# A change to a kernel

A Trainium2 kernel in raw Bass. Each change is traced through the code before it is run; then its result is given, and at the end why.

## The inputs

From the reference program:

~~~python
D_MODEL = 1024
BATCH = 1
SEQ = 512
DEPTH = 2
D_FF = 4 * D_MODEL
NORM_EPS = 1e-6
N_EVEN = (DEPTH + 1) // 2
N_ODD = DEPTH // 2
GDN_HEADS = 8
GDN_HEAD_DIM = 64
GDN_WIDTH = GDN_HEADS * GDN_HEAD_DIM
GDN_CONV = 4
GDN_CHUNK = 64
SC_WIDTH = D_MODEL - GDN_WIDTH
SC_CONV = 3
EVEN_IN = 4 * GDN_WIDTH + 2 * GDN_HEADS + 3 * SC_WIDTH
NSA_HEADS = 16
NSA_HEAD_DIM = D_MODEL // NSA_HEADS
NSA_KV_GROUPS = 4
NSA_HPG = NSA_HEADS // NSA_KV_GROUPS
NSA_KV_WIDTH = NSA_KV_GROUPS * NSA_HEAD_DIM
CMP_BLOCK = 32
CMP_STRIDE = 16
CMP_HIDDEN = 256
SEL_BLOCK = 64
N_SELECT = 16
WINDOW = 512
Q_BLOCK = 128
ODD_IN = NSA_HEADS * NSA_HEAD_DIM + 6 * NSA_KV_WIDTH + 3 * NSA_HEADS
ROPE_THETA = 500000.0
ROPE_DIM = NSA_HEAD_DIM // 4
N_HEADS = D_MODEL // 128
QK_NOPE_DIM = 64
QK_ROPE_DIM = 32
QK_HEAD_DIM = QK_NOPE_DIM + QK_ROPE_DIM
V_HEAD_DIM = 64
ATTN_WIDTH = N_HEADS * V_HEAD_DIM
Q_LORA_RANK = D_MODEL // 4
KV_LORA_RANK = D_MODEL // 4
ROPE_THETA_2 = 10000.0
N_BRANCHES = 2
def setup_inputs(seed=0):
    out = dict(first_inputs(seed))
    for name, value in second_inputs(seed + 1).items():
        if name != "x":
            out[name + "_2"] = value
    return out
def setup_inputs(seed=0):
    import zlib
    import numpy as np
    out = dict(_drawn_inputs(seed))
    spreads = {}
    factors = {'mix_norm': 4.146,
     'mlp_norm': 5.125,
     'final_norm': 5.281,
     'ev_o_norm': 8.0,
     'od_cmp_pos': 3.553,
     'norm_g_2': 4.035,
     'q_latent_g_2': 8.0,
     'kv_latent_g_2': 8.0,
     'w_uq_2': 3.502,
     'q_head_g_2': 8.0,
     'k_head_g_2': 8.0,
     'b_merge_2': 7.545}
    for name, (base, spread) in spreads.items():
        noise = np.random.default_rng([zlib.crc32(name.encode()), seed]).standard_normal(out[name].shape)
        drawn = base * np.exp(spread * noise) if base else spread * noise
        out[name] = jnp.asarray(drawn.astype(out[name].dtype))
    for name, factor in factors.items():
        out[name] = (out[name] * factor).astype(out[name].dtype)
    return out
~~~

## The kernel

This version passes the check below. Parts that the changes do not touch are left out, as marked.

~~~python
import numpy as np
from concourse import mybir
F32 = mybir.dt.float32
F32R = mybir.dt.float32r
BF16 = mybir.dt.bfloat16
ACT = mybir.ActivationFunctionType
ALU = mybir.AluOpType
AX = mybir.AxisListType.X
P = 128
T = 512
D = 1024
KT = D // P
NT = T // P
FF_PARTS = 4
RING = 3
TILES = 8
# ... lines 17 to 20 left out
N_CMP = T // 16
KC_ROW = (T + 16) // 2
MLA_H, MLA_QK, MLA_NOPE, MLA_ROPE = 8, 96, 64, 32
FG = 4
FK = T // 2 // P
ROPE_SWAP = np.roll(np.arange(MLA_ROPE), MLA_ROPE // 2)
# ... lines 27 to 32 left out
def columns(widths):
    at, out = 0, {}
# ... lines 35 to 43 left out
PARAMS, PARAMS_N = columns([
# ... lines 45 to 48 left out
def rope_rows(theta, rot, base, width):
    f4 = np.float32
    half = rot // 2
    inv = (f4(theta) ** (-np.arange(half, dtype=f4) / f4(half))).astype(f4)
    ang = np.arange(T, dtype=f4)[None, :] * inv[:, None]
    cos, sin, part = np.ones((P, T), f4), np.zeros((P, T), f4), np.zeros((P, P), f4)
# ... lines 55 to 63 left out
def constant_arrays():
# ... lines 65 to 70 left out
    phase0 = np.concatenate([
        (i // 64 == j // 64).astype(f4), (j <= i).astype(f4), np.where(i >= j, f4(0), f4(NEG)),
        pair_row.reshape(P, -1)], 1)
    cos, sin, rot = rope_rows(500000.0, NSA_D // 4, 0, NSA_D)
    t = np.arange(T).reshape(NT, P).T[:, :, None]
    c = np.arange(N_CMP)[None, None, :]
    cmp_mask = np.where((c * 16 + 31 <= t) & (c < N_CMP - 1), f4(0), f4(NEG)).reshape(P, -1)
    phase1 = np.concatenate([np.where(i <= j, f4(0), f4(NEG)), cmp_mask, rot, cos, sin], 1)
    cos, sin, _ = rope_rows(10000.0, MLA_ROPE, MLA_NOPE, P)
    half = MLA_ROPE // 2
    cos[MLA_QK:MLA_QK + half], cos[MLA_QK + half:] = -sin[MLA_NOPE:MLA_NOPE + half], sin[MLA_NOPE + half:MLA_QK]
    ang = 2 * np.pi * (np.arange(P)[:, None] * np.arange(P)[None, :] % P) / P
    norm = 1.0 / np.sqrt(T * P)
    phase2 = np.concatenate([np.cos(ang) * norm, -np.sin(ang) * norm, cos, (i // 64 == j // 64).astype(f4)], 1)
    out = [common, phase0, phase1, phase2]
    return [np.ascontiguousarray(a.astype(f4)) for a in out]
def stream_of(inp):
    blocks = []
    def pad(w, cols):
        return np.pad(w, ((0, 0), (0, cols - w.shape[1])))
    def add(tiles):
        tiles = list(tiles)
        assert len(tiles) % TILES == 0
        for n in range(0, len(tiles), TILES):
            blocks.append(np.concatenate(tiles[n:n + TILES], 1))
    def out_major(w):
# ... lines 97 to 102 stand in the diff
            add(out_major(up[:, q * D:(q + 1) * D]))
            add(out_major(down[q * D:(q + 1) * D]))
# ... lines 105 to 111 stand in the diff
        for first in (2064 + 512, 2064 + 1024, 2064):
            add(out_major(w[:, first + m * P:first + (m + 1) * P]))
    w = inp["ev_w_out"][0]
    add(out_major(w[512:]))
    add(out_major(w[:512]))
    mlp(0)
    w = inp["od_w_in"][0]
# ... lines 119 to 125 stand in the diff
    add(out_major(inp["od_w_out"][0][order]))
    mlp(1)
    ang = 2 * np.pi * (np.arange(T)[:, None] * np.arange(T)[None, :] % T) / T
    dft_even, dft_odd = np.cos(ang).astype(np.float32), np.sin(ang).astype(np.float32)
    dft_odd[0] = dft_even[T // 2]
# ... lines 131 to 139 stand in the diff
        add(out_major(np.concatenate([uq, uq[:, :, MLA_NOPE + ROPE_SWAP]], 2).reshape(256, MLA_H * P)))
        add(in_major(ukv[:, :, 1].reshape(256, 512)))
        add(out_major(za))
        add(out_major(zf))
        add(b for k in range(FK) for part in (dft_even, dft_odd) for b in in_major(part[k * P:(k + 1) * P]))
        pa, pf = out_major(inp["w_attn_proj_2"][l]), out_major(inp["w_fourier_proj_2"][l])
        for m in range(KT):
            add(out_major(ga[:, m * P:(m + 1) * P]))
            add(out_major(gf[:, m * P:(m + 1) * P]))
            add(pa[4 * m:4 * m + 4] + pf[4 * m:4 * m + 4])
        add(out_major(inp["w_out_2"][l]))
    return np.ascontiguousarray(np.stack(blocks))
def parameter_array(inp):
    out = np.zeros((P, PARAMS_N), np.float32)
    def put(name, a, n=0):
        at = PARAMS[name][0] + n
        out[:a.shape[0], at:at + a.shape[1]] = a
    def tiles(v):
        return v.reshape(-1, P).T
# ... lines 159 to 163 left out
    put("conv", inp["ev_qkv_conv"][0].reshape(4, 12, P).transpose(2, 1, 0).reshape(P, 48))
    put("sc_conv", inp["ev_sc_conv"][0].reshape(3, 4, P).transpose(2, 1, 0).reshape(P, 12))
# ... lines 166 to 187 left out
AB_ROWS = 40
# ... lines 189 to 213 left out
    if key[0] in ("kk1", "kk2", "qk"):
        return [(key[0], 2 * key[1] + s) for s in range(2)]
    if key[0] in ("y5", "d5"):
# ... lines 217 to 221 left out
def plan_core():
    block, bank, split, beside, early = {}, {}, {}, {}, set()
    uses, fills, turn, at = [0] * 8, [0] * 8, [0, 0], 0
# ... lines 225 to 227 left out
        take(key, b, key in early or pool == 1 and key[0] not in ("lat", "hs2", "kpe"))
    def take(key, b, announced=True):
# ... lines 230 to 235 left out
    def gemm(keys, blocks, pool=0, apart=False):
        nonlocal at
        if apart:
            early.update(keys[:-1])
        for key in keys:
            block[key] = (at, at + blocks - 1)
            use(key, pool)
        at += blocks
# ... lines 244 to 246 left out
        for key in keys:
# ... lines 248 to 310 left out
        for key in keys:
# ... lines 312 to 320 left out
    for l in range(LAYERS2):
# ... lines 322 to 326 left out
        for which in (1, 0):
# ... lines 328 to 349 left out
        gemm([("f", l, g) for g in range(FG)], FK)
        splits(*[("of", l, g) for g in range(FG)])
        for m in range(KT):
            each("ga", l, m, n=1)
            each("gf", l, m, n=1)
            gemm([("ya2", l, m), ("yf2", l, m)], 1, apart=True)
            splits(("m", l, m))
        each("out2", l, n=KT)
    return block, bank, split, beside, early, at
class Core:
    pass
def place(nc, c):
    at = (nc.sbuf_base + 63) // 64 * 64
    top = nc.sbuf_usable_end
    def put(name, shape, offset, dtype=F32):
        size = (4 * int(np.prod(shape[1:])) + 31) // 32 * 32
        assert offset + size <= top, (name, offset + size - top)
# ... lines 367 to 374 stand in the diff
    c.tiny, at = put("tiny", [P, 64], at)
    c.norm, at = put("norm", [P, 2, T], at)
    at_rstd = at
    c.XT, _ = put("XT", [P, 2, T], at)
    c.rstd, at = put("rstd", [P, 2, T], at)
    c.sq, at = put("sq", [P, 2, T], at)
    at = (at + 63) // 64 * 64
    phase = at
    at += 4 * PHASE_N
    at = (at + 63) // 64 * 64
# ... lines 385 to 388 left out
    h, a, local = tail, tail + 32768, at
    c.h_hi, _ = put("h_hi", [P, KT, T], h, F32R)
    c.h_lo, _ = put("h_lo", [P, KT, T], h + 16384, F32R)
# ... lines 392 to 415 left out
    c.e_row, o = put("e_row", [P, T], o)
# ... lines 417 to 421 left out
    c.S, o = put("S", [P, 4, P], h)
# ... lines 423 to 432 left out
    c.gate_row, o = put("gate_row", [P, T], o)
    c.gate, o = put("gate", [P, NT, 48], o)
# ... lines 435 to 466 left out
    c.head_t, _ = put("head_t", [P, 2, T], a + 16384)
# ... lines 468 to 476 left out
    c.kpe, _ = put("kpe", [P, T], a + 8192 + 4096)
# ... lines 478 to 481 left out
def add_semaphores(nc, ctx, c):
    def sem(name):
        return ctx.enter_context(nc.semaphore(name))
    c.raw_loaded = [sem(f"raw_loaded_{i}") for i in range(RING)]
# ... lines 486 to 495 left out
    c.w_lo_ready = sem("w_lo_ready")
    c.block_used = sem("block_used")
# ... lines 498 to 500 left out
    c.vector_step = sem("vector_step")
# ... lines 502 to 511 left out
    c.gate_ready = sem("gate_ready")
# ... lines 513 to 550 left out
def program_tensor(pe, nc, c, block, bank, split, beside, early):
    mm = nc.tensor.matmul
    ident, ones = c.common[:, 0:P], c.common[:, P:2 * P]
    sums = [0]
    def claim(key):
        b, n, _ = bank[key]
        if n:
            pe.wait_ge(c.bank_read[b], n)
        return c.psum[b]
    def claim_pair(key):
# ... lines 561 to 565 left out
        return c.pairs[b // 2]
    def fill(key):
        return c.bank_filled[bank[key][0]]
    def read(key):
        b, n, _ = bank[key]
        pe.wait_ge(c.bank_read[b], n + 1)
    def three(out, w_hi, w_lo, x_hi, x_lo, first, last):
        mm(out, w_hi, x_lo, start=first, stop=False)
        mm(out, w_lo, x_hi, start=False, stop=False)
        return mm(out, w_hi, x_hi, start=False, stop=last)
    def gemm(key, x_hi, x_lo, tile0=0, needs=None, cols=T, view=None, beside=None):
        out = claim(key)[:, 0:cols]
        if view:
            out = view(out)
        for k in range(len(x_hi)):
            b, t = block[key][0] + (tile0 + k) // TILES, (tile0 + k) % TILES
            if k == 0 or t == 0:
                pe.wait_ge(c.w_lo_ready, b + 1)
            if needs:
                needs(k)
            w = slice(t * P, t * P + P)
            ins = three(out, c.w_hi[:, b % RING, w], c.w_lo[:, b % RING, w], x_hi[k], x_lo[k],
                        k == 0, k == len(x_hi) - 1)
            if t == TILES - 1:
                ins.then_inc(c.block_used, 1)
            elif key in early and k == len(x_hi) - 1:
# ... lines 592 to 597 stand in the diff
        for k in range(n_in):
            b, half = first + k // 2, k % 2
            if half == 0:
                pe.wait_ge(c.w_lo_ready, b + 1)
            if needs:
                needs(k)
            w = slice(half * T, half * T + T)
            for tt in range(NT):
                t = slice(tt * P, tt * P + P)
                ins = three(outs[tt][:, :], x_hi[:, k, t], x_lo[:, k, t], c.w_hi[:, b % RING, w], c.w_lo[:, b % RING, w],
                            k == 0, k == n_in - 1)
            if half:
                ins.then_inc(c.block_used, 1)
            if beside:
                beside(k)
    def sum_squares(key, over, n=1, rows=P):
        out = claim(key)
        for k in range(n):
            i = sums[0]
            pe.wait_ge(c.sq_ready, i + 1)
            mm(out[0:rows, :], over, c.sq[0:rows, i % 2, :], start=k == 0, stop=k == n - 1).then_inc(c.sq_used, 1)
            sums[0] += 1
    def norm_sum(n):
        i = NORMS.index(n)
        out = claim(("ssq", n))
        pe.wait_ge(c.norm_sum, (i + 1) * (KT - 1))
        mm(out[:, :], ones, c.norm[:, i % 2, :], start=True, stop=True).then_inc(fill(("ssq", n)), 1)
    def tiles(t, n=KT, first=0):
        return [t[:, first + k, :] for k in range(n)]
    def parted(*key, first=0):
        return lambda k: pe.wait_ge(c.split_lo, split[(*key, first + k)] + 1)
    h_hi, h_lo = tiles(c.h_hi), tiles(c.h_lo)
    a_hi, a_lo = tiles(c.a_hi), tiles(c.a_lo)
    def mlp(layer):
        n = 2 * layer + 1
        for q in range(FF_PARTS):
            for m in range(KT):
                gemm(("up", layer, q, m), h_hi, h_lo, needs=parted("h", n) if q == m == 0 else None)
                if q == m == 0:
# ... lines 637 to 643 stand in the diff
    pe.wait_ge(c.phase0_loaded, 16)
    chunks = [slice(ch * P, ch * P + P) for ch in range(NT)]
    pair = [slice(64 * s, 64 * s + 64) for s in range(2)]
    low, high = pair
    AT = [(c.AT0, c.AT1)[h // 4][:, h % 4, :] for h in range(GDN_H)]
    def gates(key):
        out = claim(key)
        if key[0] == "gT":
            pe.wait_ge(c.g_ready, 1)
            for ch in range(NT):
                ins = nc.tensor.transpose(out[:, AB_ROWS * ch:AB_ROWS * ch + AB_ROWS], c.ab_row[0:AB_ROWS, chunks[ch]],
                                          ident[0:AB_ROWS, 0:AB_ROWS])
        elif key[0] == "gc":
            read(("gT",))
            ins = mm(out[:, 0:32], k0["triu"], c.tok[:, 0, :], start=True, stop=True)
        elif key[0] == "gl":
            read(("gc",))
            ins = mm(out[:, 0:32], ident[:, P - 1:P].to_broadcast([P, P]), c.tok[:, 2, :], start=True, stop=True)
# ... lines 662 to 664 left out
        elif key[0] == "gcb":
# ... lines 666 to 668 left out
            mm(out[:, :], ident[0:8, h:h + 1].to_broadcast([8, P]), c.gc_row[0:8, :], start=True, stop=False)
# ... lines 670 to 773 left out
        gemm(tile, h_hi, h_lo, beside=beside_tile(t))
# ... lines 775 to 801 left out
    for ch in range(1, NT):
# ... lines 803 to 806 left out
        out = claim(("ws", ch))
        for p in range(4):
            ins = mm(out[:, p * P:p * P + P], c.wT[:, p, t], c.S[:, p, :], start=True, stop=True)
        ins.then_inc(fill(("ws", ch)), 1)
        out = claim(("o", ch))
        for p in range(4):
            mm(out[:, p * P:p * P + P], c.S[:, p, :], c.qkv[:, p, t], start=p == 0, stop=False, skip_group_check=True)
# ... lines 814 to 818 left out
        step_out(ch)
    short_half(NT)
    sum_squares(("on", NT - 1), k0["blk64"])
    for m in range(NT + 1, KT):
        short_half(m)
    def solved(k):
        pe.wait_ge(c.split_lo, split[("ya", NT - 1)] + 1)
# ... lines 826 to 832 stand in the diff
            gemm((name, i), h_hi, h_lo)
    for kv in range(2):
        parted("kc", kv)(1)
        for m in range(2):
            rows = [[t[:, kv, :, pp:pp + 8 * (N_CMP - 1) + 1:8] for pp in range(16)] for t in (c.kc_hi, c.kc_lo)]
            gemm(("cmp1", kv, m), rows[0], rows[1], cols=5 * N_CMP,
                 view=lambda o: o.rearrange("p (g c) -> p g c", g=5))
    out = claim(("rcol",))
    pe.wait_ge(c.norm_ready, NORMS.index(2) + 1)
    for tt in range(NT):
        ins = mm(out[:, tt:tt + 1], c.norm[0:1, NORMS.index(2) % 2, tt * P:tt * P + P], ones[0:1, 0:1], start=True, stop=True)
    ins.then_inc(fill(("rcol",)), 1)
    out = claim(("gateT",))
    pe.wait_ge(c.gate_ready, 1)
    for tt in range(NT):
        ins = nc.tensor.transpose(out[:, 48 * tt:48 * tt + 48], c.gate_row[0:48, tt * P:tt * P + P], ident[0:48, 0:48])
    ins.then_inc(fill(("gateT",)), 1)
    gemm(("ks", 0), h_hi, h_lo)
    pa = {n: c.params[:, a:a + w] for n, (a, w) in PARAMS.items()}
    out = claim(("kcb",))
    read(("cmp1", 0, 0))
    read(("cmp1", 0, 1))
    for k in range(2):
        ins = mm(out[:, 0:P], pa["cmp_k_w2"][:, k * P:k * P + P], c.hid_k[:, k, :], start=k == 0, stop=k == 1)
# ... lines 857 to 874 left out
    def partners(i):
# ... lines 876 to 878 left out
        mm(out[:, :], k1["rot"], src, start=True, stop=True).then_inc(fill(("rope", i)), 1)
# ... lines 880 to 906 left out
    for i in range(len(NSA_ITEMS) + 3):
# ... lines 908 to 923 left out
        if i >= 3:
            n = i - 3
            j, qt, br = NSA_ITEMS[n]
            if qt == br == 0:
                outs[j] = claim(("o1", j))
                for s, o_rows in enumerate(halves_of):
                    r = slice(32 * ((2 * j + s) % 4), 32 * ((2 * j + s) % 4) + 32)
                    mm(outs[j][o_rows, :], c.vcb[r, 2 * (j // 4) + s, :], c.pcT[r, j // 2, :], start=True, stop=False)
            read(("t1", n))
            for kt in range(qt + 1):
                for s, o_rows in enumerate(halves_of):
                    v0 = br * 256 + (2 * (j // 4) + s) * 64
                    ins = mm(outs[j][o_rows, qt * P:qt * P + P], c.v[:, kt, v0:v0 + 64], c.probT[:, n % 4, s, kt * P:kt * P + P],
                             start=False, stop=br == 1 and kt == qt == NT - 1)
            if br == 1 and qt == NT - 1:
                ins.then_inc(c.attn_out, 1)
    for m in range(KT):
        gemm(("out", 1, m), a_hi, a_lo, needs=(lambda k: read(("o1", k))) if m == 0 else None)
    mlp(1)
    k2 = {n: c.phase2[:, a:a + w] for n, (a, w) in PHASE2.items()}
# ... lines 944 to 949 stand in the diff
                if l == 0 and name == "cq" and i == 1:
                    norm_sum(4)
                if name == "uf" and i == 1:
                    for which in (1, 0):
                        sum_squares(("lat", l, which), ones, 2)
        rope_rows_in = slice(MLA_NOPE, MLA_QK)
        out = claim(("hs2", l, "rope"))
        pe.wait_ge(c.sq_ready, sums[0] + 1)
        mm(out[:, :], ones[rope_rows_in, :], c.sq[rope_rows_in, sums[0] % 2, :], start=True, stop=True).then_inc(c.sq_used, 1)
        sums[0] += 1
        cn_hi, cn_lo = tiles(c.cn_hi, 4), tiles(c.cn_lo, 4)
        for i in range(4):
            gemm(("kn", l, i), cn_hi[2:4], cn_lo[2:4], tile0=2 * i, needs=parted("cn", l, first=2) if i == 0 else None)
        if l == 0:
            pe.wait_ge(c.phase2_loaded, 16)
        for h in range(MLA_H):
            gemm(("uq", l, h), cn_hi[0:2], cn_lo[0:2], tile0=2 * (h % 4), needs=parted("cn", l) if h == 0 else None)
# ... lines 967 to 969 left out
        for z in range(8):
            gemm((("za", "zf")[z // 4], l, z % 4), h_hi, h_lo)
            for h in {1: range(4), 3: range(4, 8)}.get(z, ()):
                sum_squares(("hs2", l, "q", h), ones[0:MLA_QK, 0:MLA_QK], rows=MLA_QK)
# ... lines 974 to 1023 left out
        for k in range(FK):
            pe.wait_ge(c.w_lo_ready, first + k + 1)
# ... lines 1026 to 1031 left out
            ins.then_inc(c.block_used, 1)
# ... lines 1033 to 1047 left out
    key = {1: ("out", 0, k), 2: ("down", 0, FF_PARTS - 1, k), 3: ("out", 1, k), "final": ("down", 1, FF_PARTS - 1, k),
           5: ("out2", 0, k)}[n]
# ... lines 1050 to 1053 left out
def program_scalar(act, nc, c, block, bank, split, early, n_blocks):
# ... lines 1055 to 1060 left out
    def weights(upto):
        while count["w"] <= min(upto, n_blocks - 1):
            b = count["w"]
            act.wait_ge(c.raw_loaded[b % RING], 16 * (b // RING + 1))
            if b >= RING:
                act.wait_ge(c.block_used, b - RING + 1)
            f(c.w_hi[:, b % RING, :], c.raw[:, b % RING, :], ACT.Copy).then_inc(c.w_hi_ready, 1)
            count["w"] += 1
    def product(key):
        weights(block[key][1] + 2)
        if key in early:
            return filled(key)
        act.wait_ge(c.block_used, block[key][1] + 1)
        return c.psum[bank[key][0]]
# ... lines 1075 to 1078 left out
    def read(key):
        b, n, _ = bank[key]
        act.wait_ge(c.bank_read[b], n + 1)
    def release(key):
        return c.bank_read[bank[key][0]]
    def step(ins):
        ins.then_inc(c.scalar_step, 1)
        count["step"] += 1
        act.wait_ge(c.scalar_step, count["step"])
# ... lines 1088 to 1092 left out
    def square(src, rows=P):
        i = count["sq"]
        f(square_buffer(i, c.sq_used, i + 1)[0:rows, :], src, ACT.Square).then_inc(c.sq_ready, 1)
        count["sq"] += 1
    def log_mean(dst, key, width, n=1, rows=P):
        count["used"] += n
        act.wait_ge(c.sq_used, count["used"])
        f(dst, c.psum[bank[key][0]][0:rows, :], ACT.Ln, bias=eps[0:rows, :], scale=1.0 / width).then_inc(release(key), 1)
    def rstds(keys, width, n=1):
        outs = [c.rstd[:, (count["rstd"] + i) % 2, :] for i in range(len(keys))]
        for key, out in zip(keys, outs):
            log_mean(out, key, width, n)
        for key, out in zip(keys, outs):
# ... lines 1106 to 1108 left out
    def hi(key, dst, after=None):
        if after:
            read(after)
        elif key in source:
            act.wait_ge(c.split_src, source[key] + 1)
        f(dst, c.stage[:, split[key] % 3, :], ACT.Copy).then_inc(c.split_hi, 1)
    def norm_tile(n, k, split_too=True):
        slot = NORMS.index(n) % 2
        x_final(act, c, bank, n, k)
        if k == 0:
            dst = c.norm[:, slot, :]
        else:
            i = count["norm_sq"]
            dst = square_buffer(i, c.norm_sum, i + 1)
            count["norm_sq"] += 1
        f(dst, c.x[:, k, :], ACT.Square).then_inc(c.norm_sq, 1)
# ... lines 1125 to 1127 left out
    def norm_root(n):
        out = c.norm[:, NORMS.index(n) % 2, :]
        f(out, filled(("ssq", n))[:, :], ACT.Ln, bias=eps, scale=1.0 / D).then_inc(release(("ssq", n)), 1)
# ... lines 1131 to 1166 left out
    ab = slice(0, AB_ROWS)
# ... lines 1168 to 1170 left out
    f(c.e_row[ab, :], c.e_row[ab, :], ACT.Ln, bias=c.common[ab, P:P + 1]).then_inc(c.g_ln_ready, 1)
# ... lines 1172 to 1183 left out
    def beside_tile(t):
        for k in range(KT):
            for key in BESIDE.get((t, k), ()):
                if key[0] == "gcb":
                    h = key[1]
                    dst, out = (c.AT0, c.AT1)[h // 4][:, h % 4, :], filled(key)
# ... lines 1190 to 1195 left out
                elif key[0] == "y5":
                    for a in range(2):
                        odd, part = slice(64 * a + 32, 64 * a + 64), (*key, a)
                        f(c.Y5[odd, :], filled(part)[odd, 0:256], ACT.Copy, scale=-1.0).then_inc(release(part), 1)
                elif key[0] == "d5":
                    part = (*key, 1)
                    f(c.XT[64:96, :, :].rearrange("p s (n e) -> p (s n) e", n=NT)[:, :, 96:128],
                      filled(part)[64:96, 0:256].rearrange("p (n e) -> p n e", n=8), ACT.Copy).then_inc(release(part), 1)
# ... lines 1204 to 1212 left out
    def inverses_back(p):
# ... lines 1214 to 1218 left out
        for b in range(4):
            dst = c.XT[32 * b:32 * b + 32, :, :].rearrange("p s (n e) -> p (s n) e", n=NT)[:, :, 32 * b:32 * b + 32]
            act.dma_start(dst, inv_t[b, :, 8 * p:8 * p + 8, :]).then_inc(c.inv_back, 16)
# ... lines 1222 to 1265 left out
        key, cols = ("ya", ch), slice(ch * P, ch * P + P)
# ... lines 1267 to 1290 left out
    f(c.gate_row[0:48, :], c.gate_row[0:48, :], ACT.Sigmoid).then_inc(c.gate_ready, 1)
# ... lines 1292 to 1304 left out
    for kv in range(2):
        for m in range(2):
# ... lines 1307 to 1309 left out
            dst, src = c.hid_k[:, m, :], out[:, 0:P]
            if kv:
                dst = c.hid_v[:, m, :].rearrange("p (g n c) -> p g n c", g=4, n=4)
                src = src.rearrange("p (g c) -> p g c", g=4).unsqueeze(2).to_broadcast([P, 4, 4, N_CMP])
            f(dst, src, ACT.Silu, bias=c.tiny[:, 8 + i:9 + i]).then_inc(release(key), 1)
    passed("ks", 0)
    key = ("kcb",)
    act.wait_ge(c.kcb_clear, 1)
    for s in range(2):
        rows = slice(64 * s, 64 * s + 64)
        src = filled(key)[rows, 0:P].rearrange("p (n s c) -> p n s c", s=2, c=N_CMP)[:, :, s]
        ins = f(c.kcb[rows, :, s, :], src, ACT.Copy)
# ... lines 1322 to 1328 left out
        key = ("pcT", qt)
# ... lines 1330 to 1345 left out
    for i in range(len(NSA_ITEMS) + 3):
        if 2 <= i < len(NSA_ITEMS) + 2:
# ... lines 1348 to 1350 left out
            f(c.probT[:, n % 4, :, 0:end], c.pairs[bank[key][0] // 2][:, :, 0:end], ACT.Copy).then_inc(release(key), 1)
# ... lines 1352 to 1367 left out
    for l in range(LAYERS2):
# ... lines 1369 to 1388 left out
        f(square_buffer(i, c.sq_used, i + 1)[rope_part, :], c.kpe[rope_part, :], ACT.Square).then_inc(c.sq_ready, 1)
# ... lines 1390 to 1397 left out
        for h in range(MLA_H):
            key = ("uq", l, h)
            f(c.q2[:, h, :], product(key)[:, :], ACT.Copy).then_inc(release(key), 1)
# ... lines 1401 to 1413 left out
        for tt in range(NT):
            key = ("v2", l, tt)
            f(c.v2[:, tt, :], product(key)[:, :], ACT.Copy).then_inc(release(key), 1)
# ... lines 1417 to 1437 left out
        for i in range(len(MLA_ITEMS) + 3):
            if 2 <= i < len(MLA_ITEMS) + 2:
                n, key = i - 2, ("t2", l, i - 2)
                filled(key)
                f(c.probT2[:, n % 2, :, :], c.pairs[bank[key][0] // 2][:, :, :], ACT.Copy).then_inc(release(key), 1)
# ... lines 1443 to 1461 left out
        for m in range(KT):
            for branch, name in enumerate(("ga", "gf")):
                key, at, gate = (name, l, m, 0), (l * 2 + branch) * KT + m, c.sig[:, 2 * (m % 2) + branch, :]
                passed(*key)
                read(key)
                f(gate, gate, ACT.Sigmoid, bias=pa["merge"][:, at:at + 1]).then_inc(c.sig_ready, 1)
# ... lines 1468 to 1476 left out
def program_vector(dve, nc, c, block, bank, split, early):
    v = nc.vector
    tt_op, stt = v.tensor_tensor, v.scalar_tensor_tensor
# ... lines 1480 to 1483 left out
    def product(key):
        if key in early:
            return filled(key)
        dve.wait_ge(c.block_used, block[key][1] + 1)
        return c.psum[bank[key][0]]
# ... lines 1489 to 1492 left out
    def read(key):
        b, n, _ = bank[key]
        dve.wait_ge(c.bank_read[b], n + 1)
    def release(key):
        return c.bank_read[bank[key][0]]
    def step(ins):
        ins.then_inc(c.vector_step, 1)
        count["step"] += 1
        dve.wait_ge(c.vector_step, count["step"])
    def rstd(rows=P):
# ... lines 1503 to 1505 left out
    def stage(key, writes=True):
# ... lines 1507 to 1509 left out
    def lo(key, hi, dst):
        dve.wait_ge(c.split_hi, split[key] + 1)
        tt_op(dst, stage(key, False), hi.bitcast(F32), ALU.subtract).then_inc(c.split_lo, 1)
    def norm_tile(n, k, gain=None):
# ... lines 1514 to 1518 left out
        if k:
# ... lines 1520 to 1522 left out
            if gain:
                lo(("h", h, k - 1), c.h_hi[:, k - 1, :], c.h_lo[:, k - 1, :])
# ... lines 1525 to 1532 left out
        return lambda k: pa[name][:, first + k:first + k + 1]
    def root(n):
        i = NORMS.index(n)
        dve.wait_ge(c.norm_ready, i + 1)
        return c.norm[:, i % 2, :]
    def sums_before_norm(n, gain, *key):
        for m in range(KT):
# ... lines 1540 to 1545 stand in the diff
    def mlp(layer, next_norm, gain):
        r = root(2 * layer + 1)
        for q in range(FF_PARTS):
            for m in range(KT + 1):
                if m < KT:
                    i, key = (layer * FF_PARTS + q) * KT + m, ("up", layer, q, m)
                    stt(c.relu[:, i % 2, :], product(key)[:, :], 0.0, r, ALU.max, ALU.mult).then_inc(release(key), 1)
# ... lines 1553 to 1559 left out
    dve.wait_ge(c.params_loaded, 16)
    gain = gains("mix_norm", 0)
    for k in range(KT + 1):
        norm_tile(0, k, gain)
    r = root(0)
    v.memset(c.XT[:, :, :], 0.0).then_inc(c.x_clear, 1)
    v.memset(c.X[:, :, :], 0.0).then_inc(c.x_clear, 1)
# ... lines 1567 to 1574 stand in the diff
        i = QKV_ORDER[n]
        key, u = ("qkv", i), c.sc[:, n % 2, :]
        y = product(key)
        tap = [pa["conv"][:, 4 * i + m:4 * i + m + 1] for m in range(4)]
        step(tt_op(u, y[:, :], r, ALU.mult))
        step(v.tensor_scalar(y[:, :], u, tap[3], None, ALU.mult))
        step(stt(y[:, 1:T], u[:, 0:T - 1], tap[2], y[:, 1:T], ALU.mult, ALU.add))
# ... lines 1582 to 1591 left out
    def beside_tile(t):
        for k in range(KT):
            for key in BESIDE.get((t, k), ()):
                if key[0] == "gT":
                    out = filled(key)[:, 0:NT * AB_ROWS].rearrange("p (n e) -> p n e", e=AB_ROWS)
# ... lines 1597 to 1606 left out
                elif key[0] == "kk1":
                    for s in range(2):
                        h = 2 * key[1] + s
                        part = ("kk1", h)
# ... lines 1611 to 1613 left out
                        for b in range(4):
                            rows = slice(32 * b, 32 * b + 32)
                            ins = tt_op(c.Ld[rows, NT * h:NT * h + NT, :], out[rows, :, rows], decay[rows, :, rows], ALU.mult)
                        ins.then_inc(release(part), 1)
                elif key[0] == "kk2":
# ... lines 1619 to 1622 left out
                    for s in range(2):
                        part = ("kk2", 2 * key[1] + s)
                        tt_op(c.MT[:, s, :], filled(part)[:, :], decay_of(part[1]), ALU.mult).then_inc(release(part), 1)
                elif key[0] == "qk":
                    for s in range(2):
                        part = ("qk", 2 * key[1] + s)
                        tt_op(decay_of(part[1]), filled(part)[:, :], decay_of(part[1]), ALU.mult).then_inc(release(part), 1)
# ... lines 1630 to 1637 left out
                elif key[0] == "d5":
                    part = (*key, 0)
                    out = filled(part)
                    v.tensor_copy(c.X[32:64, :, 0:32], tiles_of(out[32:64, 0:256], 8))
                    v.tensor_copy(c.XT[0:32, :, :].rearrange("p s (n e) -> p (s n) e", n=NT)[:, :, 32:64],
                                  tiles_of(out[0:32, 0:256], 8)).then_inc(release(part), 1)
# ... lines 1644 to 1655 left out
        key, y = ("l2", i), c.qkv[:, i, :]
# ... lines 1657 to 1666 left out
    for t, tile in enumerate(GDN_TILES):
# ... lines 1668 to 1674 left out
        elif tile[0] == "z":
            tt_op(c.z[:, tile[1], :], product(tile)[:, :], r, ALU.mult).then_inc(release(tile), 1)
        elif tile[0] == "cg":
            if tile[1]:
                lo(("yb", tile[1] - 1), c.a_hi[:, 3 + tile[1], :], c.a_lo[:, 3 + tile[1], :])
            tt_op(c.sc[:, 0, :], product(tile)[:, :], r, ALU.mult).then_inc(release(tile), 1)
# ... lines 1681 to 1694 left out
        if t == 0:
# ... lines 1696 to 1701 left out
            v.tensor_scalar(x_row, x_row, c.tiny[ab, 0:1], -1.0, ALU.mult, ALU.mult).then_inc(c.g_ready, 1)
# ... lines 1703 to 1705 left out
        if t in INVERSE_AT:
# ... lines 1707 to 1709 left out
            if INVERSE_AT[t][1] == BASE - 1:
                for half in range(2):
                    rows = slice(16 * half, 16 * half + 16)
                    v.tensor_copy(c.inv[:, rows, :], inv_rows[:, rows, :])
                    v.tensor_copy(c.invT[:, :, rows].rearrange("p m i -> p i m"), inv_rows[:, rows, :])\
                        .then_inc(release(("inv", half)), 1)
# ... lines 1716 to 1719 left out
        o, key = c.psum[bank[("o", ch)][0]], ("ya", ch)
# ... lines 1721 to 1726 left out
        key, cols = ("ya", ch), slice(ch * P, ch * P + P)
# ... lines 1728 to 1731 left out
    for ch in range(NT):
# ... lines 1733 to 1742 left out
        if ch < NT - 1:
            key = ("ds", ch)
            out = tiles_of(filled(key)[:, :], 4)
            for s, rows in enumerate(pair):
                if ch:
                    ins = tt_op(c.S[rows, :, rows], c.Sd[rows, :, :], out[rows, :, rows], ALU.add)
                else:
                    ins = v.tensor_copy(c.S[rows, :, rows], out[rows, :, rows])
# ... lines 1751 to 1760 left out
    for m in range(NT + 2, KT):
        add_to_x(("outb", m), m)
    sums_before_norm(1, gains("mlp_norm", 0), "out", 0)
    mlp(0, 2, gains("mix_norm", KT))
    v.memset(c.kc_hi[:, :, :, :].bitcast(F32), 0.0).then_inc(c.kc_pad, 1)
    v.memset(c.kc_lo[:, :, :, :].bitcast(F32), 0.0).then_inc(c.kc_pad, 1)
# ... lines 1767 to 1773 stand in the diff
            kv, i = n // 2, n % 2
            bank_key = (("kc", "vc")[kv], i)
            tt_op(stage(("kc", kv, i)), product(bank_key)[:, :], r, ALU.mult).then_inc(release(bank_key), 1)
        if n:
            kv, i = (n - 1) // 2, (n - 1) % 2
            key = ("kc", kv, i)
# ... lines 1780 to 1783 left out
            for g in range(2):
                for s in range(2):
                    rows = slice(64 * s, 64 * s + 64)
                    ins = tt_op(c.kc_lo[rows, kv, 2 * i + g, 0:T // 2], stage(key, False)[64 * g:64 * g + 64, s:T:2],
                                c.kc_hi[rows, kv, 2 * i + g, 0:T // 2].bitcast(F32), ALU.subtract)
            ins.then_inc(c.split_lo, 1)
    for i in range(8):
        stt(c.q[:, i, :], product(("q", i))[:, :], NSA_D ** -0.5, r, ALU.mult, ALU.mult).then_inc(release(("q", i)), 1)
    for kv in range(2):
        for m in range(2):
            i = 8 + 2 * kv + m
            v.tensor_copy(c.tiny[:, i:i + 1], product(("cmp1", kv, m))[:, P:P + 1]).then_inc(c.hid_bias, 1)
    v.tensor_copy(c.tiny[:, 20:24], filled(("rcol",))[:, 0:NT]).then_inc(release(("rcol",)), 1)
    v.tensor_copy(c.gate[:, :, :].rearrange("p a b -> p (a b)"), filled(("gateT",))[:, 0:NT * 48]).then_inc(release(("gateT",)), 1)
    read(("gateT",))
    def key_tile(name, i):
        dst = {"ks": c.ks, "kw": c.kw}[name]
        tt_op(dst[:, i, :], product((name, i))[:, :], r, ALU.mult).then_inc(release((name, i)), 1)
# ... lines 1802 to 1809 left out
        step(v.reduce_max(top, scores, axis=AX))
# ... lines 1811 to 1816 left out
        step(v.reduce_sum(total, e, axis=AX))
# ... lines 1818 to 1826 left out
        key, b = ("rope", i), 2 * (i % 2)
# ... lines 1828 to 1861 left out
    for i in range(len(NSA_ITEMS) + 2):
        if i < len(NSA_ITEMS):
            key, end = ("s1", i), (NSA_ITEMS[i][1] + 1) * P
            filled(key)
            v.reduce_max(c.nb[:, i % 4, 0:2], c.pairs[bank[key][0] // 2][:, :, 0:end], axis=AX, negate=True).then_inc(c.nb_ready, 1)
        if 1 <= i <= len(NSA_ITEMS):
# ... lines 1868 to 1871 left out
            for s in range(2):
                e, g = c.prob[:, n % 4, s, 0:(qt + 1) * P], NSA_H * (1 + br) + 2 * j + s
                v.tensor_scalar(e, e, c.nb[:, n % 4, 4 + s:5 + s], c.gate[:, qt, g:g + 1], ALU.mult, ALU.mult)\
# ... lines 1875 to 1887 left out
    for l in range(LAYERS2):
        r = root(4 + l)
        if l == 0:
            step(tt_op(r, r, root("final"), ALU.mult))
        for i in LATENTS:
            key = (("cq", "ckv")[i // 2], l, i % 2)
            tt_op(c.c[:, i, :], product(key)[:, :], r, ALU.mult).then_inc(release(key), 1)
        if l == 0:
# ... lines 1896 to 1903 stand in the diff
        v.memset(c.k2[swapped, :, :], 0.0).then_inc(c.k2_clear, 1)
        def group_out(g):
            key = ("uf", l, g)
            tt_op(c.u_f[:, g, :], product(key)[:, :], r, ALU.mult).then_inc(release(key), 1)
        def group_parts(g):
            u = c.u_f[:, g, :]
            read(("uf", l, g))
# ... lines 1911 to 1927 left out
        for i in range(4):
            key = ("kn", l, i)
            v.tensor_copy(c.kn[i], product(key)[:, :]).then_inc(release(key), 1)
        dve.wait_ge(c.sq_used, sq0 + 5)
        rope_sum, key = c.norm[:, 1 - NORMS.index(4 + l) % 2, :], ("hs2", l, "rope")
# ... lines 1933 to 1954 left out
        def gate_tile(z):
            key, dst = ((("za", "zf")[z // 4]), l, z % 4), (c.z_a, c.z_f)[z // 4]
            tt_op(dst[:, z % 4, :], product(key)[:, :], r, ALU.mult).then_inc(release(key), 1)
        turn_head(0)
        turn_head(1)
        for h in range(MLA_H):
            rows, i = slice(64 * (h % 2), 64 * (h % 2) + 64), h // 2
# ... lines 1962 to 1989 left out
        for i in range(len(MLA_ITEMS) + 2):
            if i < len(MLA_ITEMS):
                key = ("s2", l, i)
                filled(key)
                v.reduce_max(c.nb2[:, i % 3, 0:2], c.pairs[bank[key][0] // 2][:, :, :], axis=AX, negate=True).then_inc(c.nb2_ready, 1)
# ... lines 1995 to 2017 left out
        for g in range(FG + 1):
            if g < FG:
                key = ("f", l, g)
                tt_op(stage(("of", l, g)), product(key)[:, :], c.z_f[:, g, :], ALU.mult).then_inc(release(key), 1)
            if g:
                lo(("of", l, g - 1), c.a_hi[:, 3 + g, :], c.a_lo[:, 3 + g, :])
        for m in range(KT + 1):
            if m < KT:
                g = [c.sig[:, 2 * (m % 2) + branch, :] for branch in range(2)]
                for branch, name in enumerate(("ga", "gf")):
                    key = (name, l, m, 0)
                    tt_op(g[branch], product(key)[:, :], r, ALU.mult).then_inc(release(key), 1)
# ... lines 2030 to 2045 left out
def build(nc, in_x, in_weights, in_common, in_phase0, in_phase1, in_phase2, in_params, out):
    from contextlib import ExitStack
    block, bank, split, beside, early, n_blocks = plan_core()
    assert in_weights.shape[0] == n_blocks, (in_weights.shape, n_blocks)
    ctx = ExitStack()
    with ctx:
# ... lines 2052 to 2054 left out
        c.pairs = [ctx.enter_context(nc.psum_tensor(f"banks{2 * i}", [P, 2, T], F32)) for i in range(4)]
# ... lines 2056 to 2059 left out
        blocks = ctx.enter_context(nc.Block())
        @blocks.sync
        def _(sp):
# ... lines 2063 to 2068 left out
            with sp.Fori(1, n_blocks // RING) as turn:
                for slot in range(RING):
                    sp.wait_ge(c.w_lo_ready, (turn - 1) * RING + slot + 1)
                    sp.dma_start(c.raw[:, slot, :], in_weights[turn * RING + slot]).then_inc(c.raw_loaded[slot], 16)
            for b in range(n_blocks // RING * RING, n_blocks):
                sp.wait_ge(c.w_lo_ready, b - RING + 1)
                sp.dma_start(c.raw[:, b % RING, :], in_weights[b]).then_inc(c.raw_loaded[b % RING], 16)
# ... lines 2076 to 2081 left out
        def _(pool):
# ... lines 2083 to 2085 left out
            with pool.Fori(0, n_blocks // RING) as turn:
                for slot in range(RING):
                    pool.wait_ge(c.w_hi_ready, turn * RING + slot + 1)
                    low_part(slot).then_inc(c.w_lo_ready, 1)
            for b in range(n_blocks // RING * RING, n_blocks):
                pool.wait_ge(c.w_hi_ready, b + 1)
                low_part(b % RING).then_inc(c.w_lo_ready, 1)
# ... lines 2093 to 2116 left out
~~~

## The check

Each version is built for the chip and then run in the instruction-level simulator with its race detector on. The run must end, and the outputs must be finite and agree with the reference within bounds. A version can fail by a data race, a semaphore race, a deadlock, NaN or inf, wrong values, a read of memory that it has not written, or a refusal by the build. The simulator fills memory that was never written with NaN and refuses most reads of bytes that still belong to an earlier tile.

## Change 1, to the kernel above

~~~diff
--- before.py
+++ after.py
@@ -97,6 +97,9 @@
         return [w[k:k + P, m:m + P] for m in range(0, w.shape[1], P) for k in range(0, w.shape[0], P)]
     def in_major(w):
         return [w[k:k + P, m:m + P] for k in range(0, w.shape[0], P) for m in range(0, w.shape[1], P)]
+    def narrow(w):
+        part = pad(w, 64).reshape(KT, P, 64).transpose(1, 2, 0).reshape(P, 64 * KT)
+        blocks.append(np.concatenate([part, part], 1))
     def mlp(layer):
         up, down = inp["w_up"][layer], inp["w_down"][layer]
         for q in range(FF_PARTS):
@@ -105,7 +108,7 @@
     w = inp["ev_w_in"][0]
     ab = np.zeros((D, P), w.dtype)
     ab[:, 0:GDN_H], ab[:, 32:32 + GDN_H] = w[:, 2048:2056], w[:, 2056:2064]
-    add(out_major(ab))
+    narrow(ab[:, 0:64])
     for first in (512, 0, 1024, 1536):
         add(out_major(w[:, first:first + 512]))
     for m in range(4):
@@ -119,7 +122,7 @@
     order = [d for h in NSA_HEADS for d in range(h * NSA_D, (h + 1) * NSA_D)]
     gate = [3 * h + branch for branch in range(3) for h in NSA_HEADS]
     kc, vc, ks, vs, kw, vw = [w[:, 1024 + 256 * n:1280 + 256 * n] for n in range(6)]
-    add(out_major(pad(w[:, 2560:2608][:, gate], P)))
+    narrow(w[:, 2560:2608][:, gate])
     for part in (kc, vc, w[:, order], inp["od_cmp_k_w1"][0], inp["od_cmp_v_w1"][0], ks, kw):
         add(out_major(part))
     add(in_major(np.concatenate([vs, vw], 1)))
@@ -131,9 +134,10 @@
     for l in range(LAYERS2):
         w = inp["w_in_2"][l]
         cq, ckv, kpe, za, uf, zf, ga, gf = np.split(w, np.cumsum([256, 256, 32, 512, 512, 512, 1024]), axis=1)
-        kpe = np.concatenate([np.zeros((D, MLA_NOPE), w.dtype), kpe, kpe[:, ROPE_SWAP]], 1)
-        for part in (ckv, cq, kpe, uf):
-            add(out_major(part))
+        add(out_major(ckv))
+        add(out_major(cq))
+        narrow(np.concatenate([kpe, kpe[:, ROPE_SWAP]], 1))
+        add(out_major(uf))
         ukv = inp["w_ukv_2"][l].reshape(256, MLA_H, 2, 64)
         add(out_major(ukv[:, :, 0].reshape(256, 512)))
         uq = inp["w_uq_2"][l].reshape(256, MLA_H, MLA_QK)
@@ -367,8 +371,8 @@
         return nc.alloc_sbuf_tensor_at(name, shape, dtype, offset=offset), offset + size
     c.x, at = put("x", [P, KT, T], at)
     c.raw, at = put("raw", [P, RING, TILES * P], at)
-    c.w_hi, at = put("w_hi", [P, RING, TILES * P], at, F32R)
-    c.w_lo, at = put("w_lo", [P, RING, TILES * P], at, F32R)
+    c.w, at = put("w", [P, RING, 2, TILES * P], at, F32R)
+    c.w_hi, c.w_lo = c.w[:, :, 0], c.w[:, :, 1]
     c.stage, at = put("stage", [P, 3, T], at)
     c.common, at = put("common", [P, COMMON_N], at)
     c.params, at = put("params", [P, PARAMS_N], at)
@@ -592,6 +596,18 @@
                 ins.then_inc(fill(key), 1)
             if beside:
                 beside(k)
+    def narrow(key, needs=None):
+        out, b = claim(key), block[key][0]
+        pe.wait_ge(c.w_lo_ready, b + 1)
+        half = TILES * P // 2
+        pairs = c.w[:, b % RING].rearrange("p a e -> p (a e)")[:, half:3 * half]
+        for k in range(KT):
+            if needs:
+                needs(k)
+            w = pairs[:, k:k + (P - 1) * KT + 1:KT]
+            mm(out, w, h_lo[k], start=k == 0, stop=False)
+            ins = mm(out, w, h_hi[k], start=False, stop=k == KT - 1)
+        ins.then_inc(c.block_used, 1)
     def token_major(keys, x_hi, x_lo, n_in, needs=None, beside=None):
         outs = [claim(key) for key in keys]
         first, last = block[keys[0]]
@@ -637,7 +653,7 @@
                     norm_sum(n)
             for m in range(KT):
                 gemm(("down", layer, q, m), a_hi, a_lo, needs=parted("a", layer, q) if m == 0 else None)
-    gemm(("ab",), h_hi, h_lo, needs=parted("h", 0))
+    narrow(("ab",), needs=parted("h", 0))
     pe.wait_ge(c.common_loaded, 16)
     norm_sum(0)
     k0 = {n: c.phase0[:, a:a + w] for n, (a, w) in PHASE0.items()}
@@ -826,7 +842,7 @@
     for m in range(KT):
         gemm(("out", 0, m), a_hi[0:4], a_lo[0:4], tile0=4 * (m % 2), needs=solved if m == 0 else None)
     mlp(0)
-    gemm(("gl_gates",), h_hi, h_lo, needs=parted("h", 2))
+    narrow(("gl_gates",), needs=parted("h", 2))
     norm_sum(2)
     for name, n in (("kc", 2), ("vc", 2), ("q", 8)):
         for i in range(n):
@@ -944,6 +960,9 @@
     for l in range(LAYERS2):
         for name, n in (("ckv", 2), ("cq", 2), ("kpe", 1), ("uf", 4)):
             for i in range(n):
+                if name == "kpe":
+                    narrow((name, l, i))
+                    continue
                 gemm((name, l, i), h_hi, h_lo, needs=parted("h", 4 + l) if name == "ckv" and i == 0 else None)
                 if name == "ckv" and i == 0:
                     norm_sum(5 if l else "final")
@@ -1540,6 +1559,12 @@
             add_to_x((*key, m), m)
             norm_tile(n, m, gain)
         norm_tile(n, KT, gain)
+    def both_parts(dst, spare, key, rows, others, r):
+        out = product(key)
+        step(tt_op(spare, out[others, :], r[others, :], ALU.mult))
+        tt_op(dst, out[rows, :], r[rows, :], ALU.mult).then_inc(release(key), 1)
+        read(key)
+        step(tt_op(dst, dst, spare, ALU.add))
     def add_to_x(key, m):
         out = product(key)
         tt_op(c.x[:, m, :], c.x[:, m, :], out[:, :], ALU.add).then_inc(release(key), 1)
@@ -1567,8 +1592,7 @@
     ab = slice(0, AB_ROWS)
     x_row, e_row = c.ab_row[ab, :], c.e_row[ab, :]
     key = ("ab",)
-    tt_op(x_row, product(key)[ab, :], r[ab, :], ALU.mult).then_inc(release(key), 1)
-    read(key)
+    both_parts(x_row, e_row, key, slice(0, AB_ROWS), slice(64, 64 + AB_ROWS), r)
     step(v.tensor_scalar(x_row, x_row, pa["ab_sign"][ab, :], pa["dt_bias"][ab, :], ALU.mult, ALU.add))
     stt(e_row, x_row, -1.0, x_row, ALU.mult, ALU.max).then_inc(c.g_e_ready, 1)
     def causal_taps(n):
@@ -1767,7 +1791,7 @@
     v.memset(c.kcb[:, :, :, :], 0.0).then_inc(c.kcb_clear, 1)
     r = root(2)
     key = ("gl_gates",)
-    tt_op(c.gate_row[0:48, :], product(key)[0:48, :], r[0:48, :], ALU.mult).then_inc(release(key), 1)
+    both_parts(c.gate_row[0:48, :], c.gate_row[64:112, :], key, slice(0, 48), slice(64, 112), r)
     dve.wait_ge(c.kc_pad, 2)
     for n in range(5):
         if n < 4:
@@ -1896,8 +1920,7 @@
             dve.wait_ge(c.phase2_loaded, 16)
         pe_rows, swapped, key, k_gain = slice(MLA_NOPE, MLA_QK), slice(MLA_QK, P), ("kpe", l, 0), pa["k_head"][:, l:l + 1]
         sq0 = squares_before(l)
-        tt_op(c.kpe[MLA_NOPE:P, :], product(key)[MLA_NOPE:P, :], r[MLA_NOPE:P, :], ALU.mult).then_inc(release(key), 1)
-        read(key)
+        both_parts(c.kpe[MLA_NOPE:P, :], c.head_t[MLA_NOPE:P, 0, :], key, slice(MLA_NOPE, P), slice(0, MLA_NOPE), r)
         t0, t1 = c.head_t[pe_rows, 0, :], c.head_t[pe_rows, 1, :]
         stt(t0, c.kpe[pe_rows, :], k_gain[pe_rows, :], k2["cos_sin"][pe_rows, :], ALU.mult, ALU.mult).then_inc(c.kpe_ready, 1)
         stt(t1, c.kpe[swapped, :], k_gain[swapped, :], k2["cos_sin"][swapped, :], ALU.mult, ALU.mult)
~~~

### Trace

1. Hunks in order.
   - `stream_of` gains `narrow(w)`: one block of 1024 columns made of two equal halves. It is used for ab, the gates and kpe.
   - `w_hi` and `w_lo` become views of one tensor `c.w` [P, RING, 2, 1024].
   - The tensor program gains `narrow(key)` with 16 matmuls, called for `("ab",)`, `("gl_gates",)` and `("kpe", l, 0)`.
   - The vector program gains `both_parts`, which replaces one product by two products and an add. It touches `ab_row`/`e_row`, `gate_row` and `kpe`/`head_t`, with `release(key)` and `vector_step`.

2. Host layout. `reshape(KT, P, 64).transpose(1, 2, 0)` puts w[k*128+p, col] at `part[p, 8*col + k]`, 512 wide. Two copies give 1024 columns, the width of a block of 8 tiles. Each of the three weights was one block before (8 tiles) and is one now, so `n_blocks` and the assert in `build` hold. kpe gives 32+32 = 64 columns, the gates 48 padded to 64, and ab 64.

3. SBUF size. Old: two tensors of 3*1024*4 = 12288 bytes each. New: one of 24576. No growth. `c.w[:, :, 0]` is [P, RING, 1024], so `c.w_hi[:, b % RING, w]` selects the same shape as before.

4. Do the weight columns match? The flat row holds hi at 0..1023 and lo at 1024..2047. `pairs` is 512..1535: the second hi copy, then the first lo copy.
   - k=0 takes 0, 8, ..., 1016. Columns 0..63 are hi, and column 64 lands at 512, which is lo column 0.
   - k=3 takes 3, 11, ..., 1019.
   - k=7 ends at 7+1016 = 1023, with slice end 1024, in bounds.

   Output rows 0..63 hold w_hi·(h_lo+h_hi), rows 64..127 hold w_lo·(h_lo+h_hi). Their sum is the product.

5. Ring and bank order. `pe.wait_ge(c.w_lo_ready, b + 1)` follows both the high copy and the low part of block b. One `block_used` increment is on the last matmul, as `gemm` gave at t=7. The Trainium skill's TensorE page says matmuls complete in program order, so that increment covers all 16. `start=k == 0` is on the first of the group only, across all 128 partitions of one bank. `product(key)` waits for `block_used`. `needs(k)` precedes both reads of tile k. This closes.

6. ab. `e_row[0:40]` gets out[64:104]·r under `step`, and `ab_row[0:40]` gets out[0:40]·r. `read(key)` waits for that write, then the add runs under `step`. The following `tensor_scalar` is safe. Another engine learns of `e_row` by `g_e_ready`, incremented on the later `stt`. Closed.

7. kpe rows. Spare `head_t[64:128, 0]` takes out[0:64], dst `kpe[64:128]` takes out[64:128]: kpe lands at 64..95 and the swapped rows at 96..127, as before. `t0` overwrites the spare only after `step` has waited for the add. `head_t` was already written at this place by `t0`; rows 96..127 are the new ones. Bytes at a+16384 might overlap the low activations, but the kpe block's `block_used` comes later in PE order than the previous matmuls. No conflict in the printed lines.

8. gates: is the add legal? Its inputs are `gate_row[0:48]` and `gate_row[64:112]`, two SBUF operands starting at partitions 0 and 64. The Trainium skill's VectorE page says the back end refuses a `tensor_tensor` whose SBUF inputs start in different partitions (NCC_IBIR297), and warns of a hang with a later instruction. Test against the kernel: the `kc_lo` subtraction takes `stage(...)[64 * g:64 * g + 64, ...]` with `kc_hi[rows, ...]`; for g=0, s=1 these start at 0 and 64. That version passes this check, so the check's build evidently does not apply that refusal. As for the hang, the add is waited on by `step` before any later Vector instruction, so the exposed condition is not met. The hazard is small, though refusal stays a minor alternative.

9. gates: who consumes `gate_row`? ScalarE runs `f(c.gate_row[0:48, :], c.gate_row[0:48, :], ACT.Sigmoid).then_inc(c.gate_ready, 1)`. Which increment tells it that the row is complete? Before the change the writer was one instruction whose only increment was `release(("gl_gates",))`, a `bank_read` count. No gate-specific semaphore goes from VectorE to ScalarE in the printed lines. The wait itself is left out (lines 1267 to 1290), but ScalarE has the helper `read(key)`, and the analogous gate code prints `passed(*key)`, `read(key)`, then Sigmoid in place. A wait on that bank's release is the natural edge, and the diff alters no ScalarE line.

10. What that edge means now. In `both_parts`:
    - `step(tt_op(spare, ...))`.
    - `tt_op(dst, out[rows, :], r[rows, :], ALU.mult).then_inc(release(key), 1)`, which raises `bank_read` from n to n+1 with dst holding only the high-weight part.
    - `read(key)`: VectorE waits for n+1. ScalarE's wait for n+1 passes at the same moment.
    - `step(tt_op(dst, dst, spare, ALU.add))`: reads and writes `gate_row[0:48]`, incrementing only `vector_step`.

    ScalarE's in-place Sigmoid and VectorE's in-place add then touch the same bytes with no edge either way. `vector_step` is waited on only by VectorE in the printed lines. A later release, for example of a kc product, would cover the add, but only if the unseen wait were on that.

11. kpe, same question. ScalarE squares `c.kpe[rope_part, :]`. If its unseen wait is `kpe_ready`, incremented on `t0` after the add, it is ordered. If it is the bank release, the same race appears. The printed lines do not decide it. In either case step 10 is met earlier, in phase 1.

12. Forecast. The layout, matmuls and block counts hold. The fault ranked first is the early release in `both_parts` for `gl_gates`: the announcement precedes the final add of `gate_row`, so ScalarE's Sigmoid is expected to be unordered with it, which the race detector would report as a data race. The reservation is that the ScalarE wait is not printed. Refusal of the add with operands at partitions 0 and 64 ranks second, made unlikely by the `kc_lo` lines.

Verdict before the run: it fails with a data race (chance of passing: 20 in 100).

### Result

The version failed with a data race.

~~~text
RaceCondition: Single-core race (core 0)
READ(gate_row_102) without proper synchronization with prior op WRITE(gate_row_102) which is DVE instruction #486, but this READ is only synchronized with DVE instructions through #485.
Prior Instruction I-4045 : DVE TensorTensor wait:S[bank_read_1]>=28 out=[dt.float32@gate_row_102_set:[[512, 48], [1, 512]]] in=[dt.float32@gate_row_102_set:[[512, 48], [1, 512]], dt.float32@gate_row_102_set+32768:[[512, 48], [1, 512]]] op=AluOpType.add  update:S[vector_step]++1
Current Instruction I-1108 : ACT Activation wait:S[bank_read_1]>=28 out=[dt.float32@gate_row_102_set:[[512, 48], [1, 512]]] in=[dt.float32@gate_row_102_set:[[512, 48], [1, 512]], 0, 1, 0] func=ActivationFunctionType.Sigmoid  update:S[gate_ready]++1
~~~

## Trying a fix

Step 10 found it: DVE #486 (I-4045) is the final add in `both_parts`, incrementing only `vector_step`; Sigmoid I-1108 passes the same `bank_read_1` >= 28 and is synchronized only through #485, the product carrying `release(key)`. The release must move to the add, covering all three callers.

~~~diff
--- before.py
+++ after.py
@@ -1563,7 +1563,7 @@
         out = product(key)
         step(tt_op(spare, out[others, :], r[others, :], ALU.mult))
-        tt_op(dst, out[rows, :], r[rows, :], ALU.mult).then_inc(release(key), 1)
+        step(tt_op(dst, out[rows, :], r[rows, :], ALU.mult))
+        tt_op(dst, dst, spare, ALU.add).then_inc(release(key), 1)
         read(key)
-        step(tt_op(dst, dst, spare, ALU.add))
     def add_to_x(key, m):
         out = product(key)
~~~

The count of 28 then arrives only with the finished row, and `step` orders both products before the add. `read(key)` orders the callers' next instructions after it. The bank still gets one release per use, so counts hold and no cycle appears. Storage is unchanged. The remaining risk is a hidden fault in the later kpe call, whose spare in `head_t` shares space with tensors placed by left-out lines. Chance of passing: 88 in 100.

The patched version passed the check.

The run confirms that releasing the bank after the add orders Sigmoid behind it; the patched version was not run on a chip. The patch cures the fault and keeps the narrow weights and 16 matmuls. It gives up the overlap of the add with whatever waits for the bank's release. That it covers kpe holds by the code, but no run tested it alone. The gates' add still takes inputs at partitions 0 and 64, a place to mend.

## Why change 1 failed

The deciding rule comes from the message: a read must be ordered after the last write of the bytes it reads. Before the change, the single product was both the last read of the bank and the last write of `gate_row`, so its release protected the Sigmoid. The Trainium skill's architecture page calls unsynchronised access to the same memory a real hazard, so a chip could apply Sigmoid to a partial sum or let the add overwrite its result (not run).

The trace in hindsight. The forecast was right, by the right cause, and step 10 decided it. Step 9 rested on a left-out ScalarE wait and inferred the bank release; the message prints that wait. The result leaves step 11 open: it does not name the `kpe` pair, though the patched version now releases that key after its add too. Step 8's pair remains in the patched version, whose add still takes inputs at partitions 0 and 64. The check accepted it, so its build did not apply the refusal that step 8 names. The pair was not run on a chip.

To carry over. When one write before a release becomes several, check that the increment which the other engine waits for comes with or after the last write of the buffer it then reads, and not only after the last read of the PSUM bank.
